# Hymba layer: gated linear attention, convolution, sixteen-expert routing, per-layer embedding gate

A Trainium2 kernel in Tile, and a series of changes to it. Each change is traced through the code, then its result is given.

The kernel runs one layer on 512 tokens: a mixer with gated linear attention and a convolution, a router with 16 experts of 96 slots each, and a per-layer embedding gate. Most weights pass through the class `Stream`: the sync queue loads raw fp32 tiles into a ring of slots, the scalar engine copies each half to a rounded `hi`, the vector engine subtracts to get `lo`, and three matmuls per block combine the parts. For each expert, one-hot matmuls give token indices, `gather` fetches rows from `xgd`, gate, up and down products run on the tensor engine, and `scatter` adds the result into `xd`; the last expert's result is added by `last_add` instead. A branch, `overflow`, handles experts with more than 96 tokens. Tile orders conflicting accesses by the order of the code, and a tile's slot passes on only when every accessor of the old tile is done.

## The inputs

The reference program's inputs, by name, type and shape:

~~~text
x: float32 [1, 512, 1024]
p: float32 [1, 1, 512, 256]
g_mix: float32 [1, 1024]
w_in: float32 [1, 1024, 3088]
w_gla_gate: float32 [1, 16, 256]
b_gla_gate: float32 [1, 256]
g_gla_out: float32 [1, 128]
w_conv: float32 [1, 3, 512]
w_out: float32 [1, 1024, 1024]
g_moe: float32 [1, 1024]
w_group: float32 [1, 1024, 4]
b_group: float32 [1, 4]
w_router: float32 [1, 1024, 16]
b_router: float32 [1, 16]
w_exp_gate: float32 [1, 16, 1024, 512]
w_exp_up: float32 [1, 16, 1024, 512]
w_exp_down: float32 [1, 16, 512, 1024]
g_ple: float32 [1, 1024]
w_ple_gate: float32 [1, 1024, 1024]
w_ple_proj: float32 [1, 256, 1024]
g_final: float32 [1024]
~~~

## The kernel

This version passes the check below. Parts that the changes do not touch are left out, as marked.

~~~python
from contextlib import ExitStack
import concourse.bass as bass
import concourse.tile as tile
from concourse import mybir
from concourse.masks import make_identity
from concourse._compat import with_exitstack
F32 = mybir.dt.float32
F32R = mybir.dt.float32r
BF16 = mybir.dt.bfloat16
I32 = mybir.dt.int32
U8 = mybir.dt.uint8
AF = mybir.ActivationFunctionType
OP = mybir.AluOpType
AX = mybir.AxisListType
PSUM = bass.MemoryType.PSUM
P = 128
S = 512
D = 1024
NT = S // P
NK = D // P
NP = 2
DK = 64
DV = 128
RANK = 16
TAU = 16.0
NE = 16
NG = 4
EPG = 4
DE = 512
DPLE = 256
EPS = 1e-6
OUT_OF_RANGE = 4096.0
CAP = 96
CH = 2112
HALF = 512
REST = (0,) * 8 + (2,) * 4 + (6,) * 4
CAPS = (6,) * 12 + (5,) * 4
# ... lines 38 to 44 left out
class Stream:
    def __init__(self, nc, pool, cap):
        self.nc, self.hl, self.cap, self.rest, self.held = nc, pool, cap, 0, []
        self.free, self.specs, self.loaded, self.ready, self.live = [], [], [], [], 0
    def add_slots(self, pool, n):
        self.free += [(pool, f"raw{i}") for i in range(n)]
        self.load()
    def add(self, src, r0, nk, c0, cn, c1=None, c1n=0, gain=None):
        self.specs.append((src, r0, nk, c0, cn, c1, c1n, gain))
    def slot(self, cols, dt=F32):
        at = self.free.pop(0)
        return at, at[0].tile([P, cols], dt, tag=at[1], name=at[1])
    def give(self, at):
        if len(self.held) < self.rest:
            self.held.append(at)
        else:
            while len(self.held) > self.rest:
                self.free.append(self.held.pop(0))
            self.free.append(at)
        self.load()
    def load(self, n=99, parts=1, eng=None):
        eng = eng or self.nc.sync
        while n and self.free and self.specs:
            n -= 1
            spec = self.specs.pop(0)
            if callable(spec):
                spec()
                continue
            src, r0, nk, c0, cn, c1, c1n, gain = spec
            w = cn + c1n
            at, raw = self.slot(nk * w)
            v = raw.rearrange("p (k c) -> p k c", k=nk)
            rows = src[r0:r0 + nk * P, :].rearrange("(k p) c -> p k c", p=P)
            for i in range(parts):
                ks = slice(nk // parts * i, nk // parts * (i + 1))
                eng.dma_start(v[:, ks, :cn], rows[:, ks, c0:c0 + cn])
                if c1n:
                    eng.dma_start(v[:, ks, cn:], rows[:, ks, c1:c1 + c1n])
            self.loaded += [(raw, nk // 2, w, 0, None, gain), (raw, nk // 2, w, 1, at, gain)]
    def split(self, hi=None, lo=None, eng=None, later=False):
        eng = eng or self.nc.vector
        raw, n, w, i, at, gain = self.loaded.pop(0)
        if hi is None:
            hi = self.hl.tile([P, n * w], F32R, tag="hi", name="hi")
            lo = self.hl.tile([P, n * w], F32R, tag="lo", name="lo")
        rw = raw[:, n * w * i:n * w * (i + 1)]
        los = []
        if gain is None:
            self.nc.scalar.copy(hi, rw)
            los.append(lambda: eng.tensor_sub(lo, rw, hi.bitcast(F32)))
        else:
            for j in range(n):
                c_, g_ = slice(j * w, (j + 1) * w), gain[:, n * i + j:n * i + j + 1]
                self.nc.scalar.activation(hi[:, c_], rw[:, c_], AF.Copy, scale=g_)
                los.append(lambda c_=c_, g_=g_: eng.scalar_tensor_tensor(
                    lo[:, c_], rw[:, c_], g_, hi[:, c_].bitcast(F32), op0=OP.mult, op1=OP.subtract))
        self.ready.append([(hi[:, j * w:(j + 1) * w], lo[:, j * w:(j + 1) * w]) for j in range(n)])
        def rest():
            for lo_ in los:
                lo_()
            if at is not None:
                self.give(at)
        if later:
            self.live += 1
            return rest
        rest()
    def pump(self, n=1, eng=None):
        while n and self.loaded and self.live < self.cap:
            self.split(eng=eng)
            self.live += 1
            n -= 1
    def take(self):
        if not self.ready:
            assert self.live < self.cap
            self.pump()
        return self.ready.pop(0)
    def done(self, n=1):
        self.live -= n
@with_exitstack
def hymba_layer(ctx, tc, x, p, g_mix, w_in, w_gla_gate, b_gla_gate, g_gla_out, w_conv, w_out,
# ... lines 125 to 131 left out
    def pool(stack, name, bufs, **kw):
        return stack.enter_context(tc.tile_pool(name=name, bufs=bufs, **kw))
# ... lines 134 to 140 left out
    xgd = dram.tile([S, D], F32, name="xgd")
    xd = dram.tile([S + P, D], F32, name="xd")
    def mm_ps(name):
        return ps.tile([P, HALF], F32, tag="mm", name=name)
    def aux_ps(name):
        return psa.tile([P, HALF], F32, tag="aux", name=name)
    def half(i):
        return slice(i * HALF, (i + 1) * HALF)
    def tok(t):
        return slice(t * P, (t + 1) * P)
    W = Stream(nc, hlp, 6)
    def add_columns(src, c0, c1=None, c1n=0, gain=None):
        for i in range(2):
            W.add(src, HALF * i, 4, c0, HALF, c1, c1n, gain if gain is None else gain[:, 4 * i:4 * i + 4])
    xt = [ring.tile([P, 2 * D], F32, tag=f"x{i}", name=f"xs{i}") for i in range(2)]
    def X(t):
        return xt[t // 2][:, (t % 2) * D:(t % 2 + 1) * D]
    ident = consts.tile([P, P], F32, name="ident")
    ones = consts.tile([P, P], F32, name="ones")
    neghalf = consts.tile([P, 1], F32, name="neghalf")
    epst = consts.tile([P, 1], F32, name="epst")
    gmoe = consts.tile([P, D], F32, name="gmoe")
    cst = consts.tile([P, 40], F32, name="cst")
    wr = consts.tile([P, NK, 20], F32, name="wr")
    brt = consts.tile([P, 20], F32, name="brt")
    lg = consts.tile([P, NT, 20], F32, name="lg")
    later = consts.tile([P, 5, 4, 4], U8, name="later")
    ohg = consts.tile([P, NT, NG], F32, name="ohg")
    Aa, Af = (consts.tile([P, NT, NG, EPG], BF16, name=f"A{i}") for i in range(2))
    key = consts.tile([P, NT, NE], F32, name="key")
    iota1 = consts.tile([P, CAP], BF16, name="iota1")
    vals = consts.tile([P, NT, NE, 8], BF16, name="vals")
    onesb = consts.tile([P, P], BF16, name="onesb")
    trib = consts.tile([P, P], BF16, name="trib")
# ... lines 175 to 185 left out
    def norm_rows(v, junk, name):
        s2 = small.tile([P, 2], F32, tag="s2", name="s2" + name)
# ... lines 188 to 190 left out
        m = small.tile([P, 1], F32, tag="ms", name="ms" + name)
        ve.scalar_tensor_tensor(m, s2[:, 0:1], EPS, s2[:, 1:2], op0=OP.add, op1=OP.add)
        r = small.tile([P, 1], F32, tag="rstd", name="rs" + name)
        ge.tensor_tensor(r, m, neghalf, op=OP.pow)
        return r
    def bcast(dst, vec, n, eng=ge):
        eng.dma_start(dst, bass.AP(tensor=vec.tensor, offset=vec.offset, ap=[[0, P], [1, n]]))
# ... lines 198 to 204 left out
    def t2k(name, dt=F32):
        return t2.tile([P, HALF], dt, tag="t2", name=name)
    def txk(name, dt=F32):
        return tx.tile([P, HALF], dt, tag="tx", name=name)
    hTh = hp.tile([P, NK, S], F32R, name="hTh")
    hTl = hp.tile([P, NK, S], F32R, name="hTl")
# ... lines 211 to 216 left out
    def load_x(t):
        for i in range(2):
            sy.dma_start(X(t)[:, half(i)], x[tok(t), half(i)])
    load_x(0)
    rows = t2k("rows")[:, :P]
    wg = mc.tile([RANK, 256], F32, name="wg")
    ve.memset(rows, 0.0)
    def load_row(eng, r0, vec):
        n = vec.shape[-1] // P
        eng.dma_start(rows[r0:r0 + n, :], vec[0].rearrange("(k p) -> k p", p=P))
# ... lines 227 to 243 left out
    def small_loads():
        ge.dma_start(wr[:, :, 0:4], w_group[0].rearrange("(k p) c -> p k c", p=P))
        ge.dma_start(wr[:, :, 4:20], w_router[0].rearrange("(k p) c -> p k c", p=P))
        bcast(brt[:, 0:4], b_group[0], 4)
        bcast(brt[:, 4:20], b_router[0], 16)
        bcast(gmoe, g_moe[0], D)
    bgla, ggla, wcv = cst[:, 8:10], cst[:, 10:11], cst[:, 11:23]
    def make_cst(a, b_):
        pt = aux_ps(f"pt_rows{a}")
        pe.transpose(pt[:, :b_], rows[:b_, :], ident[:b_, :b_])
        ve.tensor_copy(cst[:, a:b_], pt[:, a:b_])
    def warm(n, pw):
        for _ in range(n):
            pe.matmul(pw[:, :P], ones, ones, start=True, stop=True)
    pw = mm_ps("pw")
    def fold_gain():
        for k in range(NK):
            ge.tensor_scalar(wr[:, k, :], wr[:, k, :], cst[:, 23 + k:24 + k], None, op0=OP.mult)
    xn, rin = {}, {}
    def norm_in(t):
        xn[t] = junk = [txk(f"xn{t}_{i}") for i in range(2)]
        rin[t] = norm_rows(X(t)[:, :], junk, f"mix{t}")
    def scale_in(t):
        junk, r = xn[t], rin[t]
        se.mul(junk[0], X(t)[:, half(0)], r)
        ve.tensor_scalar(junk[1], X(t)[:, half(1)], r, None, op0=OP.mult)
# ... lines 270 to 278 left out
    masks = {b: mc.tile([P, P // 2], U8, name=f"mask{b}") for b in (1, 2, 4, 8, 16, 32, 64)}
# ... lines 280 to 294 left out
    at_ = [mc.tile([P, RANK], F32, name=f"at{t}") for t in range(NT)]
# ... lines 296 to 302 left out
    def va_out(t, pp):
        v_ = t2k(f"v{t}")
        ve.tensor_copy(at_[t], pp[1][:, 248:264])
        se.copy(v_[:, :264], pp[0][:, :264])
        ve.tensor_copy(v_[:, 264:], pp[1][:, :248])
        vt.append(v_)
    def a_tr(t, pa):
        pe.transpose(pa[:RANK, tok(t)], at_[t], ident)
# ... lines 311 to 379 left out
    def decay1(pr):
        pz = aux_ps(f"pz{pr}")
        pe.matmul(pz, wg[:, tok(pr)], aT, start=True, stop=True)
        ab, m = dc[pr] = txk(f"ab{pr}"), txk(f"m{pr}")
        se.activation(ab, pz, AF.Abs, bias=bgla[:, pr:pr + 1])
# ... lines 385 to 393 left out
    def a_all():
        pa = aux_ps("pa")
        for t in range(NT):
            a_tr(t, pa)
        ve.tensor_copy(aT, pa[:RANK, :])
    qz = [[X(2 * i + pr)[:, half(1)].rearrange("p (c h t) -> p c h t", h=2, t=64) for pr in range(NP)]
          for i in range(2)]
    two = mc.tile([P, 2], F32, name="two")
# ... lines 402 to 411 left out
    scs = ring.tile([P, 2 * D], F32, tag="raw3", name="scs")
# ... lines 413 to 416 left out
    def lview(z, b):
        return z.rearrange("p (g u b) -> p g u b", u=2, b=b)
    def later_half(z, b):
        return z.rearrange("p (c n u b) -> p c n u b", c=NT, u=2, b=b)[:, :, :, 1, :]
# ... lines 421 to 429 left out
    def lev_exp(b):
        for Fq in fac[b]:
            se.activation(Fq, Fq, AF.Exp, scale=1.0 / TAU)
    def lev_mul(b):
        R = qz[lv.index(b) % 2]
# ... lines 435 to 441 left out
    def scores(b, cc):
        R = qz[lv.index(b) % 2]
        pl = aux_ps(f"pl{b}_{cc}").rearrange("p (c h t) -> p c h t", c=2, t=64)
        for i in range(2):
            c = 2 * cc + i
            for pr in range(NP):
                pe.matmul(pl[:, i, 2 * pr:2 * pr + 2, :], fac[b][pr][:, tok(c)], R[pr][:, c], start=True, stop=True)
        for i in range(2):
            n = 64 // b
# ... lines 451 to 454 left out
    def diag_mul(pr):
        qk[pr] = txk(f"qkd{pr}")
        ge.tensor_tensor(qk[pr], qT[pr], kT[pr], op=OP.mult)
    def diag(cc):
        pd = aux_ps(f"pdg{cc}")
        for i in range(2):
            for pr in range(NP):
                pe.matmul(pd[:, 4 * i + 2 * pr:4 * i + 2 * pr + 2], qk[pr][:, tok(2 * cc + i)], two, start=True, stop=True)
        for i in range(2):
            ve.tensor_tensor(sc[2 * cc + i], idb, pd[:, 4 * i:4 * i + 4, None].to_broadcast([P, 4, P]), op=OP.mult)
# ... lines 465 to 474 left out
    def state_mul(pr):
        e = qE[pr]
        El.append(mc.tile([P, NT], F32, name=f"el{pr}"))
# ... lines 478 to 480 left out
    Sst = [mc.tile([P, DV], F32, name=f"S{pr}") for pr in range(NP)]
    kdT = {}
    def k_tr(c):
# ... lines 484 to 486 left out
        kdT[c] = mw.tile([P, 256], F32, tag="kdT", name=f"kdT{c}")
        ve.tensor_copy(kdT[c], pk[:, :256])
    to, po_ = [], {}
    def o_mm(c):
# ... lines 491 to 496 left out
        if c:
            for pr in range(NP):
                for hf in range(2):
                    hs = slice(64 * hf, 64 * hf + 64)
                    pe.matmul(po[hf][:, tok(pr)], Sst[pr][hs, :], qE[pr][hs, tok(c)], start=False,
                              stop=(pr == NP - 1))
        to.append(X(c)[:, half(1)])
        for hf in range(2):
            ve.tensor_copy(to[c][:, 256 * hf:256 * hf + 256], po[hf][:, :256])
    def state(c):
        pd = aux_ps(f"pd{c}")
        for h in range(4):
            hs = slice(64 * (h % 2), 64 * (h % 2) + 64)
            pe.matmul(pd[hs, tok(h // 2)], kdT[c][:, h * DK:(h + 1) * DK], vt[c][:, tok(h)], start=True, stop=True)
        for pr in range(NP):
            ds_ = pd[:, tok(pr)]
# ... lines 513 to 517 left out
    def o_sq(c):
        osq[c] = txk(f"sq{c}")
        se.activation(osq[c], to[c], AF.Square)
    def o_ms(c):
        pm = aux_ps(f"pm{c}")
        pe.matmul(pm, ones, osq[c], start=True, stop=True)
        se.activation(osq[c], pm, AF.Ln, scale=1.0 / DV, bias=epst)
        se.activation(osq[c], osq[c], AF.Exp, scale=-0.5)
    def o_out(c):
        ve.scalar_tensor_tensor(to[c], to[c], ggla, osq[c], op0=OP.mult, op1=OP.mult)
# ... lines 528 to 536 left out
        def second(j=j, b=b):
            scores(b, 1)
            if j + 3 < len(lv):
                lev_sub(lv[j + 3])
# ... lines 541 to 548 left out
    def c_out(i, pj):
        cT.append(X(i)[:, half(0)])
        se.copy(cT[i], pj)
    cus = []
    def u_out(i, pj):
        cus.append(mw.tile([P, S + 2], F32, tag="cu", name=f"cu{i}", bufs=4))
        ge.memset(cus[i][:, 0:2], 0.0)
        ve.tensor_mul(cus[i][:, 2:], pj, cT[i])
    def conv(i):
        cu, w_ = cus[i], [wcv[:, j * 4 + i:j * 4 + i + 1] for j in range(3)]
        ve.tensor_scalar(cT[i], cu[:, 2:], w_[2], None, op0=OP.mult)
        ve.scalar_tensor_tensor(cT[i], cu[:, 1:S + 1], w_[1], cT[i], op0=OP.mult, op1=OP.add)
        ve.scalar_tensor_tensor(cT[i], cu[:, 0:S], w_[0], cT[i], op0=OP.mult, op1=OP.add)
    y01, yc23 = {}, {}
    def y_tiles():
        y01["c"] = ring.tile([P, 2 * D], F32R, tag="raw3", name="yc01")
        y01["g"] = ring.tile([P, 2 * D], F32R, tag="raw4", name="yg01")
        for n in "hl":
            yc23[n] = [t2k(f"yc23{n}{i}", F32R) for i in range(2)]
    def conv_dst(i, n):
        return (y01["c"][:, (n == "l") * D + 256 * i:(n == "l") * D + 256 * (i + 1)],
                yc23[n][i // 2][:, 256 * (i % 2):256 * (i % 2 + 1)])
# ... lines 571 to 576 left out
    def b_out(i, pj):
# ... lines 578 to 582 left out
        if i == 3:
            b_lo(3)
    sgs = []
    def g_out(i, pj):
        sgs.append(t2k(f"sg{i}"))
        se.activation(sgs[i], pj, AF.Silu)
    def gla_out(t):
        for i in range(4):
            tv = to[t][:, tok(2 * (i % 2) + i // 2)]
            ge.tensor_tensor(tv, tv, sgs[i][:, tok(t)], op=OP.mult)
    def gla_split(t):
        if t < 2:
# ... lines 595 to 602 left out
    def nop():
        pass
    W.specs += [lambda: read_p(), lambda: keep(pTt, F32R)]
    W.add(w_ple_proj[0], 0, 2, 0, D)
    add_columns(w_exp_gate[0, 0], 0)
# ... lines 608 to 620 left out
    merged(proj_steps([f"pB{i}" for i in range(4)], b_out),
           [lambda: conv(0), lambda: gla_out(0), lambda: conv(1), lambda: (gla_out(1), gla_split(0)),
            lambda: conv(2), lambda: (gla_out(2), gla_split(1)), lambda: conv(3),
            lambda: (gla_out(3), gla_split(2)), lambda: gla_split(3), nop, nop])
    pin, pTt, pT, wp, prj_, prjs = [], [], [], [], {}, []
    hilo = []
    def keep(tiles, dt):
        tiles.append(W.slot(2 * D, dt))
    def read_p():
        at, pi = W.slot(NT * DPLE)
        pi = pi.rearrange("p (t c) -> p t c", t=NT)
        sy.dma_start(pi, p.rearrange("(t p) c -> p t c", p=P))
        pin.extend((at, pi))
    def p_tr(k):
        pv = pTt[0][1].rearrange("p (k t) -> p k t", k=4)
        pt = aux_ps(f"ppt{k}")
        for t in range(NT):
# ... lines 638 to 642 left out
        if k == 1:
            W.give(pin[0])
    pps_ = {}
    def ple(j):
        i, k = divmod(j, 2)
        t, ci = divmod(i, 2)
        if j < 2:
            wp.extend(W.take())
        if k == 0:
            pps_[i] = mm_ps(f"pp{t}_{ci}")
        (xh, xl), (wh, wl) = pT[k], wp[k]
        for n, (a, b_) in enumerate(((xh, wh), (xh, wl), (xl, wh))):
            pe.matmul(pps_[i], a[:, tok(t)], b_[:, half(ci)], start=(k + n == 0), stop=(k == 1 and n == 2))
        if k:
            ple_out(i)
        if j == 15:
            W.done(2)
    def ple_out(i):
        t, ci = divmod(i, 2)
        prj_[t, ci] = prjs[t // 2][1][:, half(2 * (t % 2) + ci)]
        se.copy(prj_[t, ci], pps_[i])
    prj.close()
    ringb = pool(ctx, "ringb", 1, side="right", reuse_waits="tile")
    for i in range(2):
        for t in range(NT):
            sy.dma_start(X(t)[:, half(i)], x[tok(t), half(i)])
    W.add_slots(ringb, 6)
    se.preload_act_table_set("natural_log_exp_and_others")
    wo = []
    def out_proj(t, ci, at=()):
        at = dict(at)
        pp = mm_ps(f"wo{t}_{ci}")
        for k in range(NK):
            if k in at:
                at[k]()
# ... lines 678 to 680 left out
            for n, (a, b_) in enumerate(((yTh, wh), (yTh, wl), (yTl, wh))):
                pe.matmul(pp, a[k, t], b_, start=(k + n == 0), stop=(k == NK - 1 and n == 2))
        xv = X(t)[:, half(ci)]
        ve.tensor_add(xv, xv, pp)
    x1T, xg, s2m = {}, {}, {}
    junk = [t2k(f"junk{i}") for i in range(2)]
    rsm = rtp.tile([P, NT], F32, name="rsm", bufs=1)
    def x1_tr(t, i):
        pt = mm_ps(f"px_{t}_{i}")
        for k in range(4):
            pe.transpose(pt[:, tok(k)], X(t)[:, i * HALF + k * P:i * HALF + (k + 1) * P], ident)
        x1T[t, i] = mw.tile([P, HALF], F32, tag="cu", name=f"x1T{t}{i}", bufs=4)
        se.copy(x1T[t, i], pt)
    def square0(t):
        s2m[t] = small.tile([P, 2], F32, tag="s2", name=f"s2moe{t}")
        se.activation(junk[0], X(t)[:, half(0)], AF.Square, scale=D ** -0.5, accum_out=s2m[t][:, 0:1])
    def square1(t):
        v = X(t)[:, half(1)]
        ve.scalar_tensor_tensor(junk[1], v, 1.0 / D, v, op0=OP.mult, op1=OP.mult, accum_out=s2m[t][:, 1:2])
        m = small.tile([P, 1], F32, tag="ms", name=f"msmoe{t}")
        ve.scalar_tensor_tensor(m, s2m[t][:, 0:1], EPS, s2m[t][:, 1:2], op0=OP.add, op1=OP.add)
        ge.tensor_tensor(rsm[:, t:t + 1], m, neghalf, op=OP.pow)
    def gained(t, i):
        if t < 2:
            xg[t, i] = t2k(f"xg{t}_{i}")
        else:
            xg[t, i] = xg[t - 2, i]
        ve.tensor_mul(xg[t, i], X(t)[:, half(i)], gmoe[:, half(i)])
        sy.dma_start(xgd[tok(t), half(i)], xg[t, i])
    plog = {}
    def logits(t, ks=range(NK)):
        if 0 in ks:
            plog[t] = mm_ps(f"plog{t}")
        pl = plog[t]
        for k in ks:
            pe.matmul(pl[:, :20], x1T[t, k // 4][:, tok(k % 4)], wr[:, k, :], start=(k == 0), stop=(k == NK - 1))
        if NK - 1 in ks:
            ve.scalar_tensor_tensor(lg[:, t, :], pl[:, :20], rsm[:, t:t + 1], brt, op0=OP.mult, op1=OP.add)
    def route(t):
        lv_ = lg[:, t, :].rearrange("p (s j) -> p s j", j=4)
        one, two = lv_[:, :, :, None].to_broadcast([P, 5, 4, 4]), lv_[:, :, None, :].to_broadcast([P, 5, 4, 4])
        gt = rtp.tile([P, 5, 4, 4], F32, tag="gt", name=f"gt{t}")
        geq = rtp.tile([P, 5, 4, 4], F32, tag="geq", name=f"geq{t}")
# ... lines 724 to 726 left out
        won = rtp.tile([P, 5, 4], F32, tag="won", name=f"won{t}")
# ... lines 728 to 733 left out
    def rank(t):
        pr_ = mm_ps(f"prank{t}")
        av = Aa.rearrange("p t g e -> p t (g e)")
        for u in range(t + 1):
            pe.matmul(pr_[:, :NE], trib if u == t else onesb, av[:, u], start=(u == 0), stop=(u == t))
        ve.scalar_tensor_tensor(key[:, t], pr_[:, :NE], 1.0, av[:, t], op0=OP.add, op1=OP.mult)
        for e in range(2):
            ve.tensor_scalar(oh01[e][:, t, :], iota1, key[:, t, e:e + 1], None, op0=OP.is_equal)
    oh01 = [rtp.tile([P, NT, CAP], BF16, name=f"oh{i}", bufs=1) for i in range(2)]
    toki = rtp.tile([CAP, NE], I32, name="toki", bufs=1)
    rowi = rtp.tile([CAP, NE], I32, name="rowi", bufs=1)
    sw = rtp.tile([CAP, NE, 2], F32, name="sw", bufs=1)
    pslot = rtp.tile([P, 1], F32, name="pslot", bufs=1)
    ge.iota(pslot, pattern=[[0, 1]], base=S, channel_multiplier=1, allow_small_or_imprecise_dtypes=True)
    def slots(e, oh, vals, toki, rowi, sw, name, c0=0, c1=8, fill=False):
        pi = aux_ps(f"pslot{name}_{c0}")
        for t in range(NT):
            pe.matmul(pi[:CAP, c0:c1], oh[:, t, :], vals[:, t, e, c0:c1], start=(t == 0), stop=(t == NT - 1))
        if c0 == 0:
            sv = small.tile([CAP, 1], F32, tag="sv", name="sv" + name)
            ve.tensor_reduce(sv, pi[:CAP, 0:2], axis=AX.X, op=OP.add)
            if fill:
                ve.tensor_scalar(toki[:, e:e + 1], sv, OUT_OF_RANGE, S - 1.0, op0=OP.add, op1=OP.min)
            else:
                ve.tensor_scalar(toki[:, e:e + 1], sv, OUT_OF_RANGE, None, op0=OP.add)
            ve.tensor_scalar(rowi[:, e:e + 1], sv, OUT_OF_RANGE, pslot[:CAP], op0=OP.add, op1=OP.min)
        if c1 == 8:
            ve.tensor_reduce(sw[:, e], pi[:CAP, 2:8].rearrange("p (w j) -> p w j", j=3), axis=AX.X, op=OP.add)
    cmaxi = rtp.tile([P, 1], I32, name="cmaxi", bufs=1)
    cw = [rtp.tile([P, NT], F32, name=f"cw{i}", bufs=1) for i in range(2)]
    def fullest():
        cmax = rtp.tile([P, 1], F32, name="cmax", bufs=1)
        ve.tensor_reduce(cmax, pcnt[:, :NE], axis=AX.X, op=OP.max)
        ve.tensor_copy(cmaxi, cmax)
    wt = []
    sec = rtp.tile([P, NT, NE], BF16, name="sec", bufs=1)
    def weights():
        gl, el = lg[:, :, 0:4], lg[:, :, 4:20]
        gm = rtp.tile([P, NT], F32, name="gm", bufs=1)
        ve.tensor_reduce(gm, gl, axis=AX.X, op=OP.max)
        d_ = rtp.tile([P, NT, 4], F32, name="d_", bufs=1)
        ve.tensor_tensor(d_, gl, gm[:, :, None].to_broadcast([P, NT, 4]), op=OP.subtract)
        se.activation(d_, d_, AF.Exp)
        m = [rtp.tile([P, NT], F32, name=f"m{i}", bufs=1) for i in range(2)]
        wt.extend((d_, m))
        wt.append(rtp.tile([P, 5, 4, 4], F32, tag="gt", name="c_").rearrange("p a b c -> p (a b c)")[:, :NT * NE].rearrange("p (t e) -> p t e", t=NT))
        s_ = rtp.tile([P, 5, 4, 4], F32, tag="geq", name="s_").rearrange("p a b c -> p (a b c)")[:, :NT * NE].rearrange("p (t e) -> p t e", t=NT)
        wt.append(s_)
        for m_, a_ in zip(m, (Af.rearrange("p t g e -> p t (g e)"), sec)):
            ve.tensor_tensor(s_, el, a_, op=OP.mult)
            ve.tensor_reduce(m_, s_, axis=AX.X, op=OP.add)
        ve.tensor_sub(m[1], m[1], m[0])
        se.activation(m[1], m[1], AF.Exp)
    def norms():
        r3 = rtp.tile([P, NT, 3], BF16, name="r3", bufs=1)
        for j in range(3):
            ve.tensor_copy(r3[:, :, j], rsm)
            if j < 2:
                ve.tensor_tensor(rsm, rsm, r3[:, :, j], op=OP.subtract)
        ve.tensor_copy(vals[:, :, :, 5:8], r3[:, :, None, :].to_broadcast([P, NT, NE, 3]))
    def weights2():
        d_, m, c_, s_ = wt
        z_ = rtp.tile([P, NT], F32, name="z_", bufs=1)
        ve.tensor_reduce(z_, d_, axis=AX.X, op=OP.add)
        ve.scalar_tensor_tensor(z_, m[1], 1.0, z_, op0=OP.add, op1=OP.mult)
        ve.reciprocal(cw[0], z_)
        ve.tensor_mul(cw[1], cw[0], m[1])
        for d2, a_, c2 in ((c_, Af.rearrange("p t g e -> p t (g e)"), cw[0]), (s_, sec, cw[1])):
            ve.tensor_tensor(d2, a_, c2[:, :, None].to_broadcast([P, NT, NE]), op=OP.mult)
        ve.tensor_tensor(c_, c_, s_, op=OP.add)
        for j in range(2, 5):
            ve.tensor_copy(vals[:, :, :, j], c_)
            if j < 4:
                ve.tensor_tensor(c_, c_, vals[:, :, :, j], op=OP.subtract)
    pps = [mm_ps(f"wo{t}_0") for t in range(NT)]
    for k in range(NK):
        if k % 2 == 0:
            wo.extend(W.take())
        wh, wl = wo[k]
        for t in range(NT):
            for n, (a, b_) in enumerate(((yTh, wh), (yTh, wl), (yTl, wh))):
                pe.matmul(pps[t], a[k, t], b_, start=(k + n == 0), stop=(k == NK - 1 and n == 2))
        if k % 2:
            W.done()
            W.pump()
    for t in range(NT):
        xv = X(t)[:, half(0)]
        ve.tensor_add(xv, xv, pps[t])
    for t in range(NT):
# ... lines 823 to 836 left out
        if t == 1:
            W.give((ring, "raw3"))
            W.give((ring, "raw4"))
        W.pump()
    t = NT - 1
    W.done(4)
    lo0 = W.split(later=True)
    ple(0)
    x1_tr(t, 1)
    square1(t)
# ... lines 847 to 849 left out
    lo0()
    ple(1)
    ple(2)
    logits(t, range(4, NK))
    lo1 = W.split(later=True)
    for j in range(3, 6):
        ple(j)
    route(t)
    rank(t)
    ple(6)
    for e in range(2):
        slots(e, oh01[e], vals, toki, rowi, sw, f"{e}", 0, 2, fill=True)
    ve.tensor_tensor(sec, Aa.rearrange("p t g e -> p t (g e)"), Af.rearrange("p t g e -> p t (g e)"),
                     op=OP.subtract)
    pcnt = mm_ps("pcnt")
    for t in range(NT):
        pe.matmul(pcnt[:, :NE], onesb, Aa.rearrange("p t g e -> p t (g e)")[:, t], start=(t == 0), stop=(t == NT - 1))
    fullest()
    lo2 = W.split(later=True)
    mx.close()
    mo = pool(ctx, "mo", 1, reuse_waits="tile")
    rt = pool(ctx, "rt", 1, reuse_waits="tile")
    moe = ctx.enter_context(ExitStack())
    ohp = pool(moe, "ohp", 2, reuse_waits="tile")
    w2 = pool(moe, "w2", 3, reuse_waits="tile")
    xe = [mo.tile([P, D], F32, name=f"xe{i}") for i in range(2)]
    ye = [mo.tile([P, D], F32, name=f"ye{i}") for i in range(2)]
    def w2k(name, dt=F32):
        return w2.tile([P, HALF], dt, tag="w2", name=name)
    def one_hot(e, key, name, eng=ve):
        oh = ohp.tile([P, NT, CAP], BF16, tag="oh", name="oh" + name)
        for t in range(NT):
            eng.tensor_scalar(oh[:, t, :], iota1, key[:, t, e:e + 1], None, op0=OP.is_equal)
        return oh
    def gather(x_, idx):
        ge.indirect_dma_start(out=x_, out_offset=None, in_=xgd,
                              in_offset=bass.IndirectOffsetOnAxis(ap=idx, axis=0),
                              bounds_check=S - 1, oob_is_err=False)
    def col(t_, e):
        return t_[:, e:e + 1]
    def split_T(pt, name, n):
        hh, hl = (w2.tile([P, HALF if n > CAP else 4 * CAP], F32R, tag="xT", name=name + c_, bufs=10) for c_ in "hl")
        se.copy(hh[:, :4 * n], pt[:, :4 * n])
        ve.tensor_sub(hl[:, :4 * n], pt[:, :4 * n], hh[:, :4 * n].bitcast(F32))
        return [(hh[:, k * n:(k + 1) * n], hl[:, k * n:(k + 1) * n]) for k in range(4)]
    def transposed(src, name, n=CAP):
        pt = aux_ps("pt_" + name)
        for k in range(4):
            pe.transpose(pt[:, k * n:(k + 1) * n], src[:n, tok(k)], ident[:n, :n])
        return split_T(pt, name, n)
    x0 = ring.tile([P, 2 * D], F32, tag="x0", name="xe_0")
    gather(x0[:CAP, :D], col(toki, 0))
    gather(xe[1][:CAP], col(toki, 1))
    W.free.append((ring, "x1"))
    W.load()
    with tc.block():
        tc.mark_branch_hint_location("crowded", "LikelyTaken", engines=[mybir.EngineType.PE, mybir.EngineType.SP])
        for j in range(7, 11):
            ple(j)
        weights()
        se.preload_act_table_set("silu_and_others")
        norms()
        weights2()
    lo1()
    for j in range(11, 16):
        ple(j)
    def mm3(dst, xT, ws, k0, nk):
        for i, (wh, wl) in enumerate(ws):
            k = k0 + i
            xh, xl = xT[k]
            for n, (a, b_) in enumerate(((xh, wh), (xh, wl), (xl, wh))):
                pe.matmul(dst, a, b_, start=(k + n == 0), stop=(k == nk - 1 and n == 2))
    def stream_mm(dst, xT, nk, then=(), ahead=True):
        then = dict(then)
        for h in range(nk // 2):
            mm3(dst, xT, W.take(), 2 * h, nk)
            W.done()
            if h in then:
                then[h]()
            if ahead:
                W.pump()
    def scatter(y_, idx):
        ge.indirect_dma_start(out=xd, out_offset=bass.IndirectOffsetOnAxis(ap=idx, axis=0), in_=y_, in_offset=None,
                              bounds_check=S + P - 1, oob_is_err=True, compute_op=OP.add)
    done = {0, 1}
    xTs, hTs, sgs, pgs, pus = {}, {}, {}, {}, {}
    def silu(e):
        sgs[e] = w2k(f"sg{e}")
        se.activation(sgs[e][:CAP], pgs[e][:CAP], AF.Silu, scale=sw[:, e, 1:2])
    def x_tr(e, i):
        if e < NE:
            xTs.setdefault(e, []).extend(transposed(xe[e % 2][:, half(i)], f"xT{e}_{i}"))
    def slots_oh(e):
        if e < NE and e not in oh:
            oh[e] = one_hot(e, key, f"{e}")
    def slots_mm(e):
        if e < NE and e not in done:
            done.add(e)
            slots(e, oh[e], vals, toki, rowi, sw, f"{e}", fill=(e < 4))
    def rows_of(e):
        if e < NE:
            gather(xe[e % 2][:CAP], col(toki, e))
    def times_up(e):
        ve.scalar_tensor_tensor(sgs[e][:CAP], pus[e][:CAP], sw[:, e, 1:2], sgs[e][:CAP], op0=OP.mult, op1=OP.mult)
    def h_tr(e):
        hTs[e] = transposed(sgs[e], f"hT{e}")
    def overflow(free_x):
        many = nc.values_load(cmaxi[0:1, 0:1], min_val=0, max_val=S)
        with tc.If(many > CAP, preferred_fallthrough_block=True, label="crowded"):
            with tc.For_i(0, NE, 1) as ei:
                ke = rt.tile([P, NT], F32, name="ke")
                ve.tensor_copy(ke, key[:, :, bass.ds(ei, 1)].rearrange("p t o -> p (t o)"))
                va_ = rt.tile([P, NT, 8], BF16, name="va_")
                ve.tensor_copy(va_, vals[:, :, bass.ds(ei, 1), :].rearrange("p t o c -> p t (o c)"))
                def product(dst, xT, w, c0, wks):
                    rows_ = w[0, bass.ds(ei, 1)].rearrange("o r c -> (o r) c")
                    for k in range(xT.shape[-1] // CAP):
                        wk = wks[k % len(wks)]
                        sy.dma_start(wk, rows_[k * P:(k + 1) * P, c0:c0 + HALF])
                        pe.matmul(dst, xT[:, k * CAP:(k + 1) * CAP], wk, start=(k == 0),
                                  stop=(k == xT.shape[-1] // CAP - 1))
                def turned(dst, src):
                    pt = aux_ps("pt_v")
                    for k in range(4):
                        pe.transpose(pt[:, k * CAP:(k + 1) * CAP], src[:, tok(k)], ident[:CAP, :CAP])
                    ve.tensor_copy(dst, pt[:, :4 * CAP])
                xr, xv, hv, yv = xe[free_x], ye[0][:, :8 * CAP], ye[0][:, :4 * CAP], ye[1][:CAP]
                sv, wa, wb = xr[:CAP, :HALF], xr[:, HALF:], ye[0][:, HALF:]
                with tc.For_i(1, -(-S // CAP), 1):
                    ve.tensor_scalar(ke, ke, float(-CAP), None, op0=OP.add)
                    tk, rw = rt.tile([CAP, 1], I32, name="tk"), rt.tile([CAP, 1], I32, name="rw")
                    wv = rt.tile([CAP, 1, 2], F32, name="wv")
                    slots(0, one_hot(0, ke[:, :, None], "v"), va_[:, :, None, :], tk, rw, wv, "v")
                    ge.memset(xr, 0.0)
                    gather(xr[:CAP], tk)
                    for i in range(2):
                        turned(xv[:, 4 * CAP * i:4 * CAP * (i + 1)], xr[:CAP, half(i)])
                    pgv, puv = mm_ps("pgv"), mm_ps("puv")
                    product(pgv[:CAP], xv, w_exp_gate, 0, [wa])
                    product(puv[:CAP], xv, w_exp_up, 0, [wa])
                    se.activation(sv, pgv[:CAP], AF.Silu, scale=wv[:, 0, 1:2])
                    ve.scalar_tensor_tensor(sv, puv[:CAP], wv[:, 0, 1:2], sv, op0=OP.mult, op1=OP.mult)
                    turned(hv, sv)
                    for ci in range(2):
                        pdv = mm_ps("pdv")
                        product(pdv[:CAP], hv, w_exp_down, HALF * ci, [wa, wb])
                        ve.tensor_scalar(yv[:, half(ci)], pdv[:CAP], wv[:, 0, 0:1], None, op0=OP.mult)
                    scatter(yv, rw)
    ohT = rt.tile([CAP, S], F32R, name="ohT")
    cwl = rt.tile([P, NT], F32, name="cwl")
    ohl = []
    def last_one_hot():
        ohl.append(w2.tile([P, 4 * CAP], F32, tag="xT", name="ohl", bufs=10))
        for t in range(NT):
            ve.tensor_scalar(ohl[0][:, t * CAP:(t + 1) * CAP], iota1, key[:, t, NE - 1:NE], None, op0=OP.is_equal)
    def last_one_hot_tr():
# ... lines 1006 to 1010 left out
        c0 = rt.tile([P, NT], F32, name="cwl0")
# ... lines 1012 to 1014 left out
    def last_y(pd, ci):
        yh, yl = (yslot[0][1][:CAP, (2 * ci + i) * HALF:(2 * ci + i + 1) * HALF] for i in range(2))
        se.copy(yh, pd[:CAP])
        ylast.append((yh, yl))
        return lambda: ve.tensor_sub(yl, pd[:CAP], yh.bitcast(F32))
    def last_add(t, ci):
        pz = aux_ps(f"pz{t}_{ci}")
        for n, y_ in enumerate(ylast[ci]):
            pe.matmul(pz, ohT[:, tok(t)], y_, start=(n == 0), stop=(n == 1))
        x_ = X(t)[:, half(ci)]
        ve.scalar_tensor_tensor(x_, pz, cwl[:, t:t + 1], x_, op0=OP.mult, op1=OP.add)
    def read_x(t):
        if t % 2 == 0:
            xt[t // 2] = W.slot(2 * D)[1]
        sy.dma_start(X(t), xd[tok(t)])
    yslot = []
    ylast = []
    for e in range(2):
        slots(e, oh01[e], vals, toki, rowi, sw, f"{e}", 2, 8)
    overflow(0)
    xTs[0] = transposed(x0[:, half(0)], "xT0a") + transposed(x0[:, half(1)], "xT0b")
    lo2()
    W.give((ring, "x0"))
    W.give(pTt[0][0])
    pgs[0] = mm_ps("pg0")
    W.pump(1)
    stream_mm(pgs[0][:CAP], xTs[0], NK, {3: lambda: silu(0)})
    oh = {2: one_hot(2, key, "2", ve)}
    for e in range(NE - 1):
        W.rest, W.cap = REST[e], CAPS[e]
        pus[e] = mm_ps(f"pu{e}")
        if e == 0:
            then = {0: lambda: (slots_mm(2), rows_of(2), slots_oh(3)), 1: lambda: x_tr(1, 0), 2: lambda: x_tr(1, 1),
                    3: lambda: (times_up(0), slots_mm(3), rows_of(3), slots_oh(4))}
        else:
            then = {3: lambda: (times_up(e), slots_oh(e + 4))}
        stream_mm(pus[e][:CAP], xTs[e], NK, then)
        pgs[e + 1] = mm_ps(f"pg{e + 1}")
        then = {1: lambda: h_tr(e), 3: lambda: silu(e + 1)}
        if e == NE - 2:
            then[3] = lambda: (silu(e + 1), se.preload_act_table_set("sigmoid_and_others"))
        stream_mm(pgs[e + 1][:CAP], xTs[e + 1], NK, then)
        for ci in range(2):
            pd = mm_ps(f"pd{e}_{ci}")
            y_ = ye[e % 2][:CAP, half(ci)]
            if ci == 0:
                first = last_one_hot if e == NE - 4 else lambda: slots_mm(e + 4)
                then = {0: first, 1: lambda: se.activation(y_, pd[:CAP], AF.Copy, scale=sw[:, e, 0:1])}
            else:
                then = {0: lambda: (x_tr(e + 2, 0), last_one_hot_tr() if e == NE - 4 else None),
                        1: lambda: (se.activation(y_, pd[:CAP], AF.Copy, scale=sw[:, e, 0:1]), x_tr(e + 2, 1), rows_of(e + 4))}
            stream_mm(pd[:CAP], hTs[e], 4, then, ahead=(e < NE - 2 or ci == 0))
        scatter(ye[e % 2][:CAP], col(rowi, e))
    e = NE - 1
    W.rest = 0
# ... lines 1070 to 1077 left out
    W.load()
    W.pump(2)
    pus[e] = mm_ps(f"pu{e}")
    stream_mm(pus[e][:CAP], xTs[e], NK, {3: lambda: times_up(e)}, ahead=False)
    W.pump(1)
    h_tr(e)
    W.pump(2)
    wq = [[], []]
    pds = [mm_ps(f"pd{e}_{ci}") for ci in range(2)]
    for ci in range(2):
        for h in range(2):
            mm3(pds[ci][:CAP], hTs[e], W.take(), 2 * h, 4)
        W.done(2)
    moe.close()
    f2 = pool(ctx, "f2", 11, reuse_waits="tile")
    def f2k(name, dt=F32):
        return f2.tile([P, HALF], dt, tag="f2", name=name)
    x2T, rp = {}, {}
    def x2_tr(t, ci, later=False):
        pt = aux_ps(f"px2_{t}_{ci}")
        for k in range(4):
# ... lines 1099 to 1105 left out
    def norm_gate(t):
        junk = [(xe + ye)[t][:, half(i)] for i in range(2)]
        rp[t] = norm_rows(X(t)[:, :], junk, f"ple{t}")
    def gate(t, ci, at=()):
        at = dict(at)
        pg = mm_ps(f"pgate{t}_{ci}")
        for k in range(NK):
            if k in at:
                at[k]()
            mm3(pg, [None] * k + x2T[t][k:], wq[ci][k:k + 1], k, NK)
        sg = f2k(f"gate{t}_{ci}")
        se.activation(sg, pg, AF.Sigmoid, scale=rp[t])
        ve.tensor_mul(sg, sg, prj_[t, ci])
        x_ = X(t)[:, half(ci)]
        ve.tensor_add(x_, x_, sg)
    def final(t):
        j_ = (xe + ye)[t]
        r = norm_rows(X(t)[:, :], [j_[:, half(i)] for i in range(2)], f"fin{t}")
        for i in range(2):
            ve.scalar_tensor_tensor(j_[:, half(i)], X(t)[:, half(i)], r, gmoe[:, half(i)], op0=OP.mult, op1=OP.mult)
            sy.dma_start(out[tok(t), half(i)], j_[:, half(i)])
    wlo = [W.split(later=True)]
    ylo = last_y(pds[0], 0)
    wlo.append(W.split(later=True))
    wlo[0]()
    ylo()
    last_add(0, 0)
    ylo = last_y(pds[1], 1)
    x2lo = x2_tr(0, 0, later=True)
    ylo()
    x2lo()
# ... lines 1137 to 1140 left out
    def second():
        lo = x2_tr(0, 1, later=True)
        wlo = [W.split(later=True) for _ in range(2)]
        lo()
        for lo_ in wlo:
# ... lines 1146 to 1148 left out
    def third():
        norm_gate(0)
        last_add(1, 0)
        last_add(1, 1)
    def more(h):
        if h < 2:
            W.pump(1)
            wq[1].extend(W.take())
        else:
# ... lines 1158 to 1174 left out
    t = NT - 1
    cols = (half(0), slice(HALF, HALF + 256), slice(HALF + 256, D))
    sq = small.tile([P, 4], F32, tag="sq", name="sq", bufs=1)
    xg, j_ = (xe + ye)[t - 1], (xe + ye)[t]
    def weighted(i):
        c = cols[i]
        se.activation(j_[:, c], X(t)[:, c], AF.Square, scale=D ** -0.5, accum_out=sq[:, i:i + 1])
        ge.tensor_tensor(xg[:, c], X(t)[:, c], gmoe[:, c], op=OP.mult)
    weighted(0)
    pgl = [mm_ps(f"pgate_last{i}") for i in range(2)]
    for i, c in enumerate(cols[1:]):
        for k in range(NK):
            (xh, xl), (wh, wl) = x2T[t][k], wq[1][k]
            for n, (a, b_) in enumerate(((xh, wh), (xh, wl), (xl, wh))):
                pe.matmul(pgl[i][:, :256], a, b_[:, 256 * i:256 * i + 256], start=(k + n == 0),
                          stop=(k == NK - 1 and n == 2))
        sg = f2k(f"gate_last{i}")[:, :256]
        se.activation(sg, pgl[i][:, :256], AF.Sigmoid, scale=rp[t])
# ... lines 1193 to 1199 left out
    m = small.tile([P, 1], F32, tag="ms", name="ms_last")
    ve.scalar_tensor_tensor(m, sq[:, 2:3], EPS, sq[:, 3:4], op0=OP.add, op1=OP.add)
    r = small.tile([P, 1], F32, tag="rstd", name="rs_last")
# ... lines 1203 to 1208 left out
_INS = ['x', 'p', 'g_mix', 'w_in', 'w_gla_gate', 'b_gla_gate', 'g_gla_out', 'w_conv', 'w_out', 'g_moe', 'w_group',
        'b_group', 'w_router', 'b_router', 'w_exp_gate', 'w_exp_up', 'w_exp_down', 'g_ple', 'w_ple_gate',
        'w_ple_proj', 'g_final']
_OUTS = [((1, 512, 1024), 'float32')]
def kernel(**inputs):
    import numpy as _np
    import concourse.bacc as _bacc
    from concourse.bass_utils import run_bass_kernel_spmd as _run
    nc = _bacc.Bacc("TRN2", target_bir_lowering=False, num_devices=1)
    arrays, args = {}, []
    for name in _INS:
        a = _np.ascontiguousarray(inputs[name])
        arrays[f"in_{name}_dram"] = a
        args.append(nc.dram_tensor(f"in_{name}_dram", a.shape, mybir.dt.from_np(a.dtype), kind="ExternalInput").ap())
    for i, (shape, dtype) in enumerate(_OUTS):
        dt = mybir.dt.from_np(_np.dtype(dtype))
        args.append(nc.dram_tensor(f"out_{i}_dram", shape, dt, kind="ExternalOutput").ap())
    with tile.TileContext(nc) as tc:
        hymba_layer(tc, *args)
    r = _run(nc, [arrays], core_ids=[0])
    return r.results[0]["out_0_dram"]
~~~

## The check

Each version is built for the chip and then run in the instruction-level simulator with its race detector on. The run must end, and the outputs must be finite and agree with the reference within bounds. A version can fail by a data race (a PSUM bank conflict among them), a semaphore race, a deadlock, NaN or inf, wrong values, a read of memory that it has not written, or a refusal by the build. The simulator fills memory that was never written with NaN and refuses most reads of bytes that still belong to an earlier tile. Tile gives a tile its slot at its first write; tiles of one tag take their slots in the order in which the code first writes them, while other ready work may be reordered; a deadlock over slots is found when the kernel is built.

## Change 1, to the kernel above

~~~diff
--- before.py
+++ after.py
@@ -657,6 +657,7 @@
             ple_out(i)
         if j == 15:
             W.done(2)
+            W.give(pTt[0][0])
     def ple_out(i):
         t, ci = divmod(i, 2)
         prj_[t, ci] = prjs[t // 2][1][:, half(2 * (t % 2) + ci)]
@@ -866,6 +867,7 @@
         pe.matmul(pcnt[:, :NE], onesb, Aa.rearrange("p t g e -> p t (g e)")[:, t], start=(t == 0), stop=(t == NT - 1))
     fullest()
     lo2 = W.split(later=True)
+    lo1()
     mx.close()
     mo = pool(ctx, "mo", 1, reuse_waits="tile")
     rt = pool(ctx, "rt", 1, reuse_waits="tile")
@@ -902,17 +904,17 @@
     gather(xe[1][:CAP], col(toki, 1))
     W.free.append((ring, "x1"))
     W.load()
-    with tc.block():
-        tc.mark_branch_hint_location("crowded", "LikelyTaken", engines=[mybir.EngineType.PE, mybir.EngineType.SP])
-        for j in range(7, 11):
-            ple(j)
-        weights()
-        se.preload_act_table_set("silu_and_others")
-        norms()
-        weights2()
-    lo1()
+    for j in range(7, 11):
+        ple(j)
+    weights()
+    se.preload_act_table_set("silu_and_others")
+    lo2()
+    norms()
     for j in range(11, 16):
         ple(j)
+    xT = transposed(x0[:, half(0)], "xT0a") + transposed(x0[:, half(1)], "xT0b")
+    W.give((ring, "x0"))
+    weights2()
     def mm3(dst, xT, ws, k0, nk):
         for i, (wh, wl) in enumerate(ws):
             k = k0 + i
@@ -932,7 +934,7 @@
         ge.indirect_dma_start(out=xd, out_offset=bass.IndirectOffsetOnAxis(ap=idx, axis=0), in_=y_, in_offset=None,
                               bounds_check=S + P - 1, oob_is_err=True, compute_op=OP.add)
     done = {0, 1}
-    xTs, hTs, sgs, pgs, pus = {}, {}, {}, {}, {}
+    xTs, hTs, sgs, pgs, pus = {0: xT}, {}, {}, {}, {}
     def silu(e):
         sgs[e] = w2k(f"sg{e}")
         se.activation(sgs[e][:CAP], pgs[e][:CAP], AF.Silu, scale=sw[:, e, 1:2])
@@ -955,7 +957,7 @@
         hTs[e] = transposed(sgs[e], f"hT{e}")
     def overflow(free_x):
         many = nc.values_load(cmaxi[0:1, 0:1], min_val=0, max_val=S)
-        with tc.If(many > CAP, preferred_fallthrough_block=True, label="crowded"):
+        with tc.If(many > CAP, preferred_fallthrough_block=False):
             with tc.For_i(0, NE, 1) as ei:
                 ke = rt.tile([P, NT], F32, name="ke")
                 ve.tensor_copy(ke, key[:, :, bass.ds(ei, 1)].rearrange("p t o -> p (t o)"))
@@ -1029,16 +1031,12 @@
         sy.dma_start(X(t), xd[tok(t)])
     yslot = []
     ylast = []
+    pgs[0] = mm_ps("pg0")
+    W.pump(1)
+    stream_mm(pgs[0][:CAP], xTs[0], NK, {3: lambda: silu(0)})
     for e in range(2):
         slots(e, oh01[e], vals, toki, rowi, sw, f"{e}", 2, 8)
     overflow(0)
-    xTs[0] = transposed(x0[:, half(0)], "xT0a") + transposed(x0[:, half(1)], "xT0b")
-    lo2()
-    W.give((ring, "x0"))
-    W.give(pTt[0][0])
-    pgs[0] = mm_ps("pg0")
-    W.pump(1)
-    stream_mm(pgs[0][:CAP], xTs[0], NK, {3: lambda: silu(0)})
     oh = {2: one_hot(2, key, "2", ve)}
     for e in range(NE - 1):
         W.rest, W.cap = REST[e], CAPS[e]
~~~

The change removes the hinted block, runs `lo1` and `lo2` earlier, gives `pTt` back inside `ple`, and places expert 0's transposes and gate product before the weight `slots` calls and `overflow(0)`. Two things are to be checked: whether the `pTt` slot is refilled only after the last `ple` matmul has read `pT`, and whether `sw[:, 0, 1:2]` is written before `silu(0)` reads it.

`ple(15)` is i = 7, k = 1. It issues three matmuls on `pT[1]` and `wp[1]`, then `ple_out(7)`, then `W.done(2)`, and only then `W.give(pTt[0][0])`. A refill is a new tile of the same pool and tag, which gets the slot when all accessors of the old tile are done. No `ple` step follows j = 15, so that refill waits for the last reader.

`slots` writes `sw` only under `if c1 == 8:`. The calls made before `lo2 = W.split(later=True)` pass 0 and 2, so they fill `toki` and `rowi` alone. The calls with 2 and 8 now stand after `stream_mm(pgs[0][:CAP], xTs[0], NK, {3: lambda: silu(0)})`.

Inside that call, h = 3 runs `silu(0)`, whose `scale=sw[:, e, 1:2]` reads 96 values. `norms` and `weights2` have filled `vals`, but nothing has reduced it into `sw`. Dependencies follow the code, so the later reduce waits for this read and not the reverse. The activation reads bytes never written; on a chip it would scale by leftover SBUF bytes.

Verdict: it reads memory that it has not written, or goes out of bounds.

Result: the version read memory that it had not written, or went out of bounds.

~~~text
RuntimeError: Attempt to read data for sbuf tensor sw_1740 (id: 213) accessed memory that's uninitialized
~~~

## Change 2, to the kernel above

~~~diff
--- before.py
+++ after.py
@@ -866,6 +866,7 @@
         pe.matmul(pcnt[:, :NE], onesb, Aa.rearrange("p t g e -> p t (g e)")[:, t], start=(t == 0), stop=(t == NT - 1))
     fullest()
     lo2 = W.split(later=True)
+    lo1()
     mx.close()
     mo = pool(ctx, "mo", 1, reuse_waits="tile")
     rt = pool(ctx, "rt", 1, reuse_waits="tile")
@@ -909,10 +910,10 @@
         weights()
         se.preload_act_table_set("silu_and_others")
         norms()
+        lo2()
         weights2()
-    lo1()
-    for j in range(11, 16):
-        ple(j)
+        for j in range(11, 16):
+            ple(j)
     def mm3(dst, xT, ws, k0, nk):
         for i, (wh, wl) in enumerate(ws):
             k = k0 + i
@@ -1033,7 +1034,6 @@
         slots(e, oh01[e], vals, toki, rowi, sw, f"{e}", 2, 8)
     overflow(0)
     xTs[0] = transposed(x0[:, half(0)], "xT0a") + transposed(x0[:, half(1)], "xT0b")
-    lo2()
     W.give((ring, "x0"))
     W.give(pTt[0][0])
     pgs[0] = mm_ps("pg0")
~~~

The change calls `lo1()` before `mx.close()`, and moves `lo2()` and the `ple` steps 11 to 15 into the block that carries the `crowded` hint. Two things are to be checked: whether the raw slot that `lo1()` gives back is reloaded only after both its halves are split, and whether every wait inside the block is met by work before or within it.

`load` enters each raw tile in `loaded` as two halves, index 0 with `None` and index 1 with `at`, and `split` pops them in that order. A give from `lo1()` belongs to a second half, so its first half was popped earlier, and `lo0()` has already been called. `rest` runs every entry of `los` before `self.give(at)`. The new tile's DMA therefore follows the copies into `hi` and the subtractions of both halves, and its slot comes free only when those accessors are done.

Between the splits of `lo1` and `lo2` stand `ple(3)` to `ple(6)` and the routing, with no `take`. If `lo1` ends a raw tile, `lo2` is the first half of the next, its `at` is `None`, and the block holds no give and no load. If not, the give of `lo2` refills a slot only after copies and subtractions that all stand before it in the code.

What the block reads from outside is issued before it, among it `wp` (taken at j < 2), `pT`, `lg`, `Af`, `sec`, `rsm` and the copy into the `hi` of `lo2`. Each `pps_` sum that the block touches is closed by its odd step and read by `se.copy` inside the block. No instruction there needs one that follows it.

Verdict: it passes the check.

Result: the version passed the check.

## Change 3, to the kernel above

~~~diff
--- before.py
+++ after.py
@@ -657,6 +657,7 @@
             ple_out(i)
         if j == 15:
             W.done(2)
+            W.give(pTt[0][0])
     def ple_out(i):
         t, ci = divmod(i, 2)
         prj_[t, ci] = prjs[t // 2][1][:, half(2 * (t % 2) + ci)]
@@ -866,6 +867,7 @@
         pe.matmul(pcnt[:, :NE], onesb, Aa.rearrange("p t g e -> p t (g e)")[:, t], start=(t == 0), stop=(t == NT - 1))
     fullest()
     lo2 = W.split(later=True)
+    lo1()
     mx.close()
     mo = pool(ctx, "mo", 1, reuse_waits="tile")
     rt = pool(ctx, "rt", 1, reuse_waits="tile")
@@ -902,17 +904,17 @@
     gather(xe[1][:CAP], col(toki, 1))
     W.free.append((ring, "x1"))
     W.load()
-    with tc.block():
-        tc.mark_branch_hint_location("crowded", "LikelyTaken", engines=[mybir.EngineType.PE, mybir.EngineType.SP])
-        for j in range(7, 11):
-            ple(j)
-        weights()
-        se.preload_act_table_set("silu_and_others")
-        norms()
-        weights2()
-    lo1()
+    for j in range(7, 11):
+        ple(j)
+    weights()
+    se.preload_act_table_set("silu_and_others")
+    norms()
+    lo2()
+    weights2()
     for j in range(11, 16):
         ple(j)
+    xT = transposed(x0[:, half(0)], "xT0a") + transposed(x0[:, half(1)], "xT0b")
+    W.give((ring, "x0"))
     def mm3(dst, xT, ws, k0, nk):
         for i, (wh, wl) in enumerate(ws):
             k = k0 + i
@@ -932,7 +934,7 @@
         ge.indirect_dma_start(out=xd, out_offset=bass.IndirectOffsetOnAxis(ap=idx, axis=0), in_=y_, in_offset=None,
                               bounds_check=S + P - 1, oob_is_err=True, compute_op=OP.add)
     done = {0, 1}
-    xTs, hTs, sgs, pgs, pus = {}, {}, {}, {}, {}
+    xTs, hTs, sgs, pgs, pus = {0: xT}, {}, {}, {}, {}
     def silu(e):
         sgs[e] = w2k(f"sg{e}")
         se.activation(sgs[e][:CAP], pgs[e][:CAP], AF.Silu, scale=sw[:, e, 1:2])
@@ -955,7 +957,7 @@
         hTs[e] = transposed(sgs[e], f"hT{e}")
     def overflow(free_x):
         many = nc.values_load(cmaxi[0:1, 0:1], min_val=0, max_val=S)
-        with tc.If(many > CAP, preferred_fallthrough_block=True, label="crowded"):
+        with tc.If(many > CAP, preferred_fallthrough_block=False):
             with tc.For_i(0, NE, 1) as ei:
                 ke = rt.tile([P, NT], F32, name="ke")
                 ve.tensor_copy(ke, key[:, :, bass.ds(ei, 1)].rearrange("p t o -> p (t o)"))
@@ -1029,16 +1031,13 @@
         sy.dma_start(X(t), xd[tok(t)])
     yslot = []
     ylast = []
-    for e in range(2):
-        slots(e, oh01[e], vals, toki, rowi, sw, f"{e}", 2, 8)
-    overflow(0)
-    xTs[0] = transposed(x0[:, half(0)], "xT0a") + transposed(x0[:, half(1)], "xT0b")
-    lo2()
-    W.give((ring, "x0"))
-    W.give(pTt[0][0])
+    def first_weights():
+        for e in range(2):
+            slots(e, oh01[e], vals, toki, rowi, sw, f"{e}", 2, 8)
     pgs[0] = mm_ps("pg0")
     W.pump(1)
-    stream_mm(pgs[0][:CAP], xTs[0], NK, {3: lambda: silu(0)})
+    stream_mm(pgs[0][:CAP], xTs[0], NK, {2: first_weights, 3: lambda: silu(0)})
+    overflow(0)
     oh = {2: one_hot(2, key, "2", ve)}
     for e in range(NE - 1):
         W.rest, W.cap = REST[e], CAPS[e]
~~~

The change removes the hinted block, gives `pTt` back inside `ple`, runs `lo1` and `lo2` earlier, and moves expert 0's gate product before `overflow(0)`, with `first_weights` as a step of it. Two things are to be checked: whether `first_weights` fills `sw[:, 0, 1:2]` before `silu(0)` reads it, and whether `overflow(0)` writes only parts of `xe` and `ye` that hold nothing still needed.

`stream_mm` calls `then[h]()` after the matmuls of step h, so `first_weights` at h = 2 precedes `silu(0)` at h = 3. For e = 0 and 1 it sums four matmuls over `vals[:, t, e, c0:c1]` with columns 2 to 8, then reduces them in threes into `sw[:, e]`. Columns 5 to 8 come from `norms()` and 2 to 5 from `weights2()`, both earlier. The sums use an `aux` tile, which has its own bank; the Trainium skill's PSUM page says a starting matmul clears written bits only in its bank, so `pgs[0]` keeps adding. The activation waits for the reduce as a read after a write.

`overflow(0)` sets `xr = xe[0]` and otherwise uses `ye[0]` and `ye[1]`. Expert 0's rows were gathered into `x0` and already transposed into `xTs[0]`. Expert 1's rows lie in `xe[1]`, which the branch leaves alone. `xe[0]` is first gathered by `rows_of(2)`, and `ye` is first filled by the down products; both come later. The branch's `slots` call writes its own `wv`, and `sgs[0]` sits in pool `w2`. Nothing live is overwritten.

Verdict: it passes the check.

Result: the version passed the check.

## Change 4, on top of change 3

~~~diff
--- before.py
+++ after.py
@@ -915,6 +915,7 @@
         ple(j)
     xT = transposed(x0[:, half(0)], "xT0a") + transposed(x0[:, half(1)], "xT0b")
     W.give((ring, "x0"))
+    weights2()
     def mm3(dst, xT, ws, k0, nk):
         for i, (wh, wl) in enumerate(ws):
             k = k0 + i
@@ -1031,12 +1032,11 @@
         sy.dma_start(X(t), xd[tok(t)])
     yslot = []
     ylast = []
-    def first_weights():
-        for e in range(2):
-            slots(e, oh01[e], vals, toki, rowi, sw, f"{e}", 2, 8)
     pgs[0] = mm_ps("pg0")
     W.pump(1)
-    stream_mm(pgs[0][:CAP], xTs[0], NK, {2: first_weights, 3: lambda: silu(0)})
+    stream_mm(pgs[0][:CAP], xTs[0], NK, {3: lambda: silu(0)})
+    for e in range(2):
+        slots(e, oh01[e], vals, toki, rowi, sw, f"{e}", 2, 8)
     overflow(0)
     oh = {2: one_hot(2, key, "2", ve)}
     for e in range(NE - 1):
~~~

The change adds a `weights2()` call after `x0` is given back, and replaces `first_weights` by the same `slots` calls after expert 0's gate product. Two things are to be checked: whether a repeated `weights2` leaves the same values in `vals[:, :, :, 2:5]`, and whether `sw[:, 0, 1:2]` is written before `silu(0)` reads it.

`weights2` reads `d_`, `m`, `sec` and `Af` and writes none of them. `z_` is reduced afresh from `d_`, `cw[0]` and `cw[1]` are written whole, and the loop over `c_` and `s_` overwrites both. The remainder that the first call left in `c_` after two subtractions is gone, so the three bf16 pieces in `vals[:, :, :, 2:5]` come out the same.

In the version it starts from, `first_weights` ran at step 2 of the gate product. Now the only dictionary entry is `{3: lambda: silu(0)}`, and the two `slots` calls with 2 and 8 follow the whole `stream_mm`. `slots` writes `sw` only under `if c1 == 8:`; the earlier calls with 0 and 2 stop at `toki` and `rowi`.

So at h = 3 `silu(0)` takes `scale=sw[:, e, 1:2]` for 96 partitions while no instruction before it in the code writes `sw`. The later `tensor_reduce` is ordered behind this read as a write after a read. The activation reads unwritten bytes, and a chip would scale expert 0's gate by leftovers.

Verdict: it reads memory that it has not written, or goes out of bounds.

Result: the version read memory that it had not written, or went out of bounds.

~~~text
RuntimeError: Attempt to read data for sbuf tensor sw_1740 (id: 213) accessed memory that's uninitialized
~~~

## Change 5, to the kernel above

~~~diff
--- before.py
+++ after.py
@@ -866,6 +866,7 @@
         pe.matmul(pcnt[:, :NE], onesb, Aa.rearrange("p t g e -> p t (g e)")[:, t], start=(t == 0), stop=(t == NT - 1))
     fullest()
     lo2 = W.split(later=True)
+    lo1()
     mx.close()
     mo = pool(ctx, "mo", 1, reuse_waits="tile")
     rt = pool(ctx, "rt", 1, reuse_waits="tile")
@@ -902,17 +903,17 @@
     gather(xe[1][:CAP], col(toki, 1))
     W.free.append((ring, "x1"))
     W.load()
+    for j in range(7, 11):
+        ple(j)
+    weights()
+    se.preload_act_table_set("silu_and_others")
+    norms()
+    lo2()
+    weights2()
     with tc.block():
         tc.mark_branch_hint_location("crowded", "LikelyTaken", engines=[mybir.EngineType.PE, mybir.EngineType.SP])
-        for j in range(7, 11):
+        for j in range(11, 16):
             ple(j)
-        weights()
-        se.preload_act_table_set("silu_and_others")
-        norms()
-        weights2()
-    lo1()
-    for j in range(11, 16):
-        ple(j)
     def mm3(dst, xT, ws, k0, nk):
         for i, (wh, wl) in enumerate(ws):
             k = k0 + i
@@ -945,17 +946,17 @@
     def slots_mm(e):
         if e < NE and e not in done:
             done.add(e)
-            slots(e, oh[e], vals, toki, rowi, sw, f"{e}", fill=(e < 4))
+            slots(e, oh[e], vals, toki, rowi, sw, f"{e}")
     def rows_of(e):
         if e < NE:
             gather(xe[e % 2][:CAP], col(toki, e))
     def times_up(e):
-        ve.scalar_tensor_tensor(sgs[e][:CAP], pus[e][:CAP], sw[:, e, 1:2], sgs[e][:CAP], op0=OP.mult, op1=OP.mult)
+        ve.tensor_mul(sgs[e][:CAP], sgs[e][:CAP], pus[e][:CAP])
     def h_tr(e):
         hTs[e] = transposed(sgs[e], f"hT{e}")
     def overflow(free_x):
         many = nc.values_load(cmaxi[0:1, 0:1], min_val=0, max_val=S)
-        with tc.If(many > CAP, preferred_fallthrough_block=True, label="crowded"):
+        with tc.If(many > CAP, preferred_fallthrough_block=False):
             with tc.For_i(0, NE, 1) as ei:
                 ke = rt.tile([P, NT], F32, name="ke")
                 ve.tensor_copy(ke, key[:, :, bass.ds(ei, 1)].rearrange("p t o -> p (t o)"))
@@ -1033,7 +1034,6 @@
         slots(e, oh01[e], vals, toki, rowi, sw, f"{e}", 2, 8)
     overflow(0)
     xTs[0] = transposed(x0[:, half(0)], "xT0a") + transposed(x0[:, half(1)], "xT0b")
-    lo2()
     W.give((ring, "x0"))
     W.give(pTt[0][0])
     pgs[0] = mm_ps("pg0")
~~~

The change runs `lo1` and `lo2` earlier, keeps only the last `ple` steps in the hinted block, and drops `fill` in `slots_mm`, the `sw` factor in `times_up` and the `crowded` label. Two things are to be checked: whether every row of `xe[0]` that `x_tr(2, 0)` reads has been written, and whether `sgs[e]` carries the row norm for the up product.

`rows_of(2)` gathers into `xe[0][:CAP]` with `bounds_check=S - 1` and `oob_is_err=False`, so an index above 511 leaves its row untouched. An empty slot matches no token, `sv` is 0, and without `fill` its `toki` becomes 4096. Two choices for 512 tokens over 16 experts average 64 rows against 96 slots.

Expert 0's rows lie in `x0` and expert 1's in `xe[1]`, so outside the branch no earlier gather fills `xe[0]`. The branch, with its `ge.memset(xr, 0.0)`, runs only when some expert passes 96 tokens. In pass e = 0, `x_tr(e + 2, 0)` transposes `src[:n, tok(k)]` with n = 96, unwritten rows included, and their NaN fill reaches the PSUM tile of expert 2.

`xgd` holds rows times `gmoe` without the norm. `silu` applies `sw[:, e, 1:2]` to the gate only, and `ve.tensor_mul(sgs[e][:CAP], sgs[e][:CAP], pus[e][:CAP])` leaves the up product unscaled. This second fault shows only when finished outputs are compared; the NaN stands long before. On a chip finite leftovers would reach only spare rows of `xd`, but the missing norm would still be wrong.

Verdict: it produces NaN or inf.

Result: the version produced NaN or inf.

~~~text
NonfiniteError: pt_xT2_0_2829 has 6550 nan elements, 13.326009114583334%
~~~

## Change 6, to the kernel above

~~~diff
--- before.py
+++ after.py
@@ -866,6 +866,7 @@
         pe.matmul(pcnt[:, :NE], onesb, Aa.rearrange("p t g e -> p t (g e)")[:, t], start=(t == 0), stop=(t == NT - 1))
     fullest()
     lo2 = W.split(later=True)
+    lo1()
     mx.close()
     mo = pool(ctx, "mo", 1, reuse_waits="tile")
     rt = pool(ctx, "rt", 1, reuse_waits="tile")
@@ -902,17 +903,17 @@
     gather(xe[1][:CAP], col(toki, 1))
     W.free.append((ring, "x1"))
     W.load()
+    for j in range(7, 11):
+        ple(j)
+    weights()
+    se.preload_act_table_set("silu_and_others")
+    norms()
+    lo2()
+    weights2()
     with tc.block():
         tc.mark_branch_hint_location("crowded", "LikelyTaken", engines=[mybir.EngineType.PE, mybir.EngineType.SP])
-        for j in range(7, 11):
+        for j in range(11, 16):
             ple(j)
-        weights()
-        se.preload_act_table_set("silu_and_others")
-        norms()
-        weights2()
-    lo1()
-    for j in range(11, 16):
-        ple(j)
     def mm3(dst, xT, ws, k0, nk):
         for i, (wh, wl) in enumerate(ws):
             k = k0 + i
@@ -1033,7 +1034,6 @@
         slots(e, oh01[e], vals, toki, rowi, sw, f"{e}", 2, 8)
     overflow(0)
     xTs[0] = transposed(x0[:, half(0)], "xT0a") + transposed(x0[:, half(1)], "xT0b")
-    lo2()
     W.give((ring, "x0"))
     W.give(pTt[0][0])
     pgs[0] = mm_ps("pg0")
~~~

The change calls `lo1()` before `mx.close()`, runs `lo2()` before `weights2()`, and leaves only the `ple` steps 11 to 15 in the block with the `crowded` hint. Two things are to be checked: whether the `pps_[5]` sum stays intact from `ple(10)` outside the block to `ple(11)` inside it, and whether the slot given by `lo1()` is reloaded only after its last read.

Step j = 10 is i = 5, k = 0: it makes `pps_[5]` and issues three matmuls, the first with start true. Step j = 11 adds three with start false, then `ple_out(5)` copies the sum. Between them `weights`, `norms`, `lo2` and `weights2` issue scalar and vector work on SBUF only. A tile of 512 fp32 columns is one 2 KiB bank, and the Trainium skill's PSUM page says a starting matmul clears written bits in its own bank alone and that matmuls complete in program order. The four sums in `pps` show at least four `mm` slots; the block needs three, for `pps_[5]` to `pps_[7]`. The open tile keeps its slot until its copy.

`load` attaches `at` only to the half with index 1, and `loaded.pop(0)` takes index 0 first. `lo0()` has been called before `lo1 = W.split(later=True)`. Within `lo1()`, `rest` issues its subtractions and then `self.give(at)`, so the refilling DMA belongs to a new tile of that tag. That tile gets its slot when the `hi` copies and `lo` subtractions of both halves are done.

Verdict: it passes the check.

Result: the version passed the check.
